# A change to a kernel

A Trainium2 kernel in Tile. Each change is traced through the code before it is run; then its result is given, and at the end why.

## The inputs

From the reference program:

~~~python
D_MODEL = 1024
BATCH = 1
SEQ = 256
DEPTH = 2
RWKV_HEADS = 8
RWKV_HEAD_DIM = 64
RWKV_WIDTH = RWKV_HEADS * RWKV_HEAD_DIM
DECAY_LORA = 64
ICLR_LORA = 64
GATE_LORA = 128
RWKV_GN_EPS = 64e-5
RWKV_COLS = 3 * RWKV_WIDTH + DECAY_LORA + ICLR_LORA + GATE_LORA
RWKV_SPLITS = (RWKV_WIDTH, 2 * RWKV_WIDTH, 3 * RWKV_WIDTH, 3 * RWKV_WIDTH + DECAY_LORA, 3 * RWKV_WIDTH + DECAY_LORA + ICLR_LORA)
NSA_Q_HEADS = 8
NSA_KV_HEADS = 2
NSA_GROUP = NSA_Q_HEADS // NSA_KV_HEADS
NSA_HEAD_DIM = 64
NSA_WIDTH = NSA_Q_HEADS * NSA_HEAD_DIM
CMP_STRIDE = 16
CMP_BLOCK = 2 * CMP_STRIDE
CMP_HIDDEN = 256
SEL_BLOCK = 64
SEL_TOPK = 16
WINDOW = 512
Q_BLOCK = 128
FORCE_SCORE = 1e4
NEG_INF = -1e30
ROPE_THETA = 500000.0
ROPE_DIM = NSA_HEAD_DIM // 4
KV_COLS = 6 * NSA_KV_HEADS * NSA_HEAD_DIM
NSA_GATE_COLS = 3 * NSA_Q_HEADS
MERGE_COLS = 2 * D_MODEL
IN_COLS = RWKV_COLS + NSA_WIDTH + KV_COLS + NSA_GATE_COLS + MERGE_COLS
N_EXPERTS = 16
N_GROUPS = 4
TOP_K = 2
D_EXPERT = 512
~~~

The reference program's inputs, by name, type and shape:

~~~text
x: float32 [1, 256, 1024]
c: float32 [1, 1024]
w_ada: float32 [2, 1024, 6144]
b_ada: float32 [2, 6144]
norm_g: float32 [2, 2, 1024]
w_in: float32 [2, 1024, 5144]
b_in: float32 [2, 5144]
rwkv_mu: float32 [2, 1792]
rwkv_w0: float32 [2, 512]
rwkv_w2: float32 [2, 64, 512]
rwkv_a0: float32 [2, 512]
rwkv_a2: float32 [2, 64, 512]
rwkv_g2: float32 [2, 128, 512]
rwkv_k_k: float32 [2, 512]
rwkv_k_a: float32 [2, 512]
rwkv_r_k: float32 [2, 8, 64]
rwkv_gn_g: float32 [2, 512]
rwkv_gn_b: float32 [2, 512]
qk_norm_g: float32 [2, 4, 64]
cmp_pos: float32 [2, 2, 32, 64]
cmp_w1: float32 [2, 2, 2048, 256]
cmp_w2: float32 [2, 2, 256, 64]
w_up_rwkv: float32 [2, 512, 1024]
w_up_nsa: float32 [2, 512, 1024]
w_out: float32 [2, 1024, 1024]
router_w: float32 [1024, 16]
router_b: float32 [16]
exp_w_gate: float32 [2, 16, 1024, 512]
exp_w_up: float32 [2, 16, 1024, 512]
exp_w_down: float32 [2, 16, 512, 1024]
~~~

## The kernel

This version passes the check below. Parts that the changes do not touch are left out, as marked.

~~~python
import itertools
import math
from contextlib import ExitStack, contextmanager
import numpy as np
import concourse.bass as bass
import concourse.tile as tile
from concourse import mybir
from concourse._compat import with_exitstack
F32 = mybir.dt.float32
F32R = mybir.dt.float32r
I32 = mybir.dt.int32
AF = mybir.ActivationFunctionType
ALU = mybir.AluOpType
AX = mybir.AxisListType
T = 256
D = 1024
L = 2
NK = D // 128
NE = 16
FIRST = (4, 5, 12, 13)
CAPS = (32,) * 5 + (64,) * 6 + (96,)
UNITS = (((0, 32), (1, 32), (2, 32), (3, 32)), ((11, 96), (4, 32)), ((5, 64), (6, 64)), ((7, 64), (8, 64)), ((9, 64), (10, 64)))
LATER = 0
PW = (1, 2, 4, 12)
STEPS = "x0 p0 x1 p1 a i0 a i1 k c0 a b x2 p2 h0 i2 a c1 x3 h1 p3 i3 a q0 z c2 c3 q1 m4 r"
K = dict(mlo=0, olo=0, at='a', pt='a', ss='v', ch=0, kp='v', bon='p', al='v', ysq='p', ya='p', yc='v', tha='p', ar='p', m='v', rsq='a', rope='p', ps=(2, 2, 2, 1, 1), mab=(0, 0, 0))
MS, MP, MQ = K["mab"]
XB = 4
SQV = 0
DUM = 0
RA_N, RB_N, RC_N, RE_N = 3, 5, 8, 2
NEG = -1e30
TINY = float(np.finfo(np.float32).tiny)
DEC = 0.5 * math.exp(-0.5)
GELU_C = math.sqrt(2.0 / math.pi)
MAGIC = float(0x5F3759DF)
V_ADA, V_NG, V_BIN, V_MU, V_W0, V_A0, V_KK, V_KA, V_RK, V_GNG, V_GNB, V_BM, V_C = (
    0, 48, 64, 78, 92, 96, 100, 104, 108, 112, 116, 120, 136)
NV = 144
C_ID, C_TRI, C_IO, C_LOW, C_KEY = 0, 128, 256, 512, 528
NC = 544
C_B64, C_SM, C_AM, C_CM, C_B8, C_LM, C_BM, C_DJ, C_RM, C_COS, C_SIN, C_CC, C_CS, C_RI, C_ST = (
    0, 128, 384, 640, 768, 896, 1088, 1096, 1104, 1360, 1376, 1392, 1400, 1408, 1410)
NR_ = 1442
R_B, R_G = 0, 1304
NR = 1304 + 256
M_WA, M_G2, M_C2, M_CP, M_WG = 0, 512, 1024, 1280, 1312
NM = 1312 + 192
def _rope(pos):
    inv = np.power(np.float32(500000.0), -np.arange(8, dtype=np.float32) * np.float32(2.0) / np.float32(16))
    ang = pos.astype(np.float32)[:, None] * inv[None, :].astype(np.float32)
    return np.cos(ang).astype(np.float32), np.sin(ang).astype(np.float32)
def _constants():
# ... lines 54 to 85 left out
    c[:32, C_CC:C_CC + 8] = np.tile(co, (2, 1))
    c[:32, C_CS:C_CS + 8] = np.tile(si, (2, 1))
# ... lines 88 to 92 left out
def tile_trunk(ctx: ExitStack, tc: tile.TileContext, a: dict, layers=L, dump=None):
    nc = tc.nc
    ve, ac, po, pe, sp = nc.vector, nc.scalar, nc.gpsimd, nc.tensor, nc.sync
    dump = dump or (lambda *x: None)
    cst = ctx.enter_context(tc.tile_pool(name="cst", bufs=1))
    ringa = ctx.enter_context(tc.tile_pool(name="ringa", bufs=RA_N, reuse_waits="tile"))
    lay = ctx.enter_context(tc.tile_pool(name="lay", bufs=1))
    tn = ctx.enter_context(tc.tile_pool(name="tn", bufs=2))
    phase = {}
    def psum_phase(name, **bufs):
        if phase:
            phase["stack"].close()
        phase["stack"] = ExitStack()
        phase["pool"] = phase["stack"].enter_context(
            tc.tile_pool(name="ps" + name, bufs=2, space=bass.MemoryType.PSUM, reuse_waits="tile"))
        phase["bufs"] = bufs
    def ps(tag):
        return phase["pool"].tile([128, 512], F32, name="ps_" + tag, tag=tag, bufs=phase["bufs"][tag])
    C = cst.tile([128, NC], F32, name="C")
    ac.dma_start(C[:, 0:128], a["cst"][:, 0:128])
    ident = C[:, C_ID:C_ID + 128]
    ones = cst.tile([128, 128], F32, name="ones")
    ve.memset(ones, 1.0)
    part32 = cst.tile([128, 1], F32, name="part32")
    ve.memset(part32, 1.0 / 32)
    mhalf = cst.tile([128, 1], F32, name="mhalf")
    ve.memset(mhalf, -0.5)
    xT = cst.tile([128, NK, T], F32, name="xT")
    rw = cst.tile([128, NK * NE + NE], F32, name="rw")
    @contextmanager
    def later(n):
        tc.cur_priority += n
        yield
        tc.cur_priority -= n
    def load(name, *idx, pool=None):
        w = (pool or ringa).tile([128, 2048], F32, name="w", tag="w")
        src = a[name]
        for i in idx:
            src = src[i]
        sp.dma_start(w, src)
        return w
    def rsqrt_n(x, n, pool, parts=128):
        it = pool.tile([128, n], I32, name="rs_i", tag=f"rs_i{n}", bufs=2)[:parts]
        h = pool.tile([128, n], F32, name="rs_h", tag=f"rs_h{n}", bufs=2)[:parts]
        t = pool.tile([128, n], F32, name="rs_t", tag=f"rs_t{n}", bufs=2)[:parts]
# ... lines 138 to 141 left out
        for i in range(3):
            ve.tensor_mul(t, y, y)
            ve.tensor_mul(t, t, h)
            y2 = pool.tile([128, n], F32, name="rs_y", tag=f"rs_y{n}_{i % 2}", bufs=2)[:parts]
# ... lines 146 to 148 left out
    def rsqrt(x, n, pool, parts=128):
        if n not in PW:
            return rsqrt_n(x, n, pool, parts)
        y = pool.tile([128, n], F32, name="rs", tag=f"rs{n}")[:parts]
        persist["pow"] = po.tensor_tensor(y, x, mhalf[:parts].to_broadcast([parts, n]), op=ALU.pow)
        return y
    ENG = {"p": po, "v": ve, "a": ac}
    def cp(e, out, x):
        if e == "a":
            ac.activation(out, x, AF.Copy)
        else:
            ENG[e].tensor_copy(out, x)
    def sqr(e, out, x):
        if e == "a":
            ac.activation(out, x, AF.Square)
        else:
            ENG[e].tensor_mul(out, x, x)
    def bc(ap, shape):
        return ap.to_broadcast(shape)
    def load_vec(l, e=ac):
        v = lay.tile([128, NV], F32, name="vec", tag="vec", bufs=2)
        e.dma_start(v, a["vec"][l])
        return v
    def ada_begin(v):
        cs = lay.tile([128, NK], F32, name="cs", tag="cs")
        ac.activation(cs, v[:, V_C:V_C + 8], AF.Tanh, scale=0.5)
        ve.tensor_scalar(cs, cs, 0.5, 0.5, op0=ALU.mult, op1=ALU.add)
        ve.tensor_mul(cs, cs, v[:, V_C:V_C + 8])
        return cs
    def ada_piece(l, ci, mod, v, crow, pool):
        for j in range(4):
            w = pool.tile([128, D], F32, name="wa", tag="wa")
            sp.dma_start(w, a["ada"][l, ci, j // 2, :, (j % 2) * D:(j % 2) * D + D])
            o = 4 * ci + j
            ve.tensor_tensor_reduce(w, w, crow, 1.0, 0.0, op0=ALU.mult, op1=ALU.add, accum_out=mod[:, o:o + 1])
        ve.tensor_add(mod[:, ci * 4:ci * 4 + 4], mod[:, ci * 4:ci * 4 + 4], v[:, V_ADA + ci * 4:V_ADA + ci * 4 + 4])
    def sumsq(p, d, sq):
        ac.activation(sq, xT[:, d, :], AF.Square)
        j = 32 * (d % 4)
        pe.matmul(p[j:j + 32, 0:T], lhsT=ones[:, 0:32], rhs=sq, start=(d < 4), stop=(d >= 4), skip_group_check=True)
    def sumsq_end(p, r):
        ac.activation(r, p[:, 0:T], AF.Copy)
        p = ps("tr")
        for tt in range(2):
            pe.matmul(p[:, tt:tt + 1], lhsT=r[:, tt * 128:tt * 128 + 128], rhs=part32, start=True, stop=True)
        return p
    def norm_rs(p):
        ms = tn.tile([128, 2], F32, name="ms", tag="ms")
        ve.tensor_scalar(ms, p[:, 0:2], 1.0 / D, 1e-6, op0=ALU.mult, op1=ALU.add)
        return rsqrt(ms, 2, tn)
    def norm_gain(v, which, mod, sc0):
        G = tn.tile([128, NK], F32, name="ng", tag="ng")
        for i in (0, 4):
            o = V_NG + 8 * which + i
            ve.scalar_tensor_tensor(G[:, i:i + 4], mod[:, sc0 + i:sc0 + i + 4], 1.0, v[:, o:o + 4], op0=ALU.add, op1=ALU.mult)
        return G
    def rs_rows(rs):
        pr = ps("tr")
        for tt in range(2):
            pe.matmul(pr[:, tt * 128:tt * 128 + 128], lhsT=rs[:, tt:tt + 1].to_broadcast([128, 128]), rhs=ident,
                      start=True, stop=True)
        return pr
    def norm_apply(h2, pr, G, mod, sh0, room):
        for k in range(NK):
            t = room[k // 4][:, k % 4]
            sh = mod[:, sh0 + k:sh0 + k + 1]
            ve.scalar_tensor_tensor(t, xT[:, k, :], G[:, k:k + 1], pr[:, 0:T], op0=ALU.mult, op1=ALU.mult)
            ac.activation(h2[0][:, k, :], t, AF.Identity, bias=sh)
            ve.scalar_tensor_tensor(h2[1][:, k, :], t, sh, h2[0][:, k, :].bitcast(F32), op0=ALU.add, op1=ALU.subtract)
    def split(hi, lo, x, e=ve):
        ac.activation(hi, x, AF.Copy)
        e.tensor_sub(lo, x, hi.bitcast(F32))
    def split_w(pool, w, e=ve):
        wh, wl = [pool.tile([128, NK, 128], F32R, name=f"w2{i}", tag=f"w2{i}") for i in range(2)]
        split(wh, wl, w, e)
        return wh, wl
    def mm3(out, w2, x2, ks=range(NK)):
        for j in range(2):
            for k in ks:
                for i in range(2 - j):
                    pe.matmul(out, lhsT=w2[i][:, k, :], rhs=x2[j][:, k, :], start=(k == ks[0] and not (i or j)),
                              stop=(k == ks[-1] and j == 1), skip_group_check=True)
    persist = {}
    psum_phase("A0", **dict(zip(("mm", "tr", "rw", "sq", "rc"), K["ps"])))
    v = load_vec(0, sp)
    sp.dma_start(xT, a["x"])
    cs = ada_begin(v)
    mod = lay.tile([128, 48], F32, name="mod", tag="mod", bufs=2)
    with tc.tile_pool(name="start", bufs=8, reuse_waits="tile") as start:
        csx = start.tile([128, NK, 32], F32, name="csx", tag="csx", bufs=1)
        ve.tensor_copy(csx, bc(cs.unsqueeze(2), [128, NK, 32]))
        x2 = start.tile([128, NK, T], F32, name="x2", tag="x2", bufs=1)
        ac.activation(x2, xT, AF.Square)
        sq = start.tile([128, T], F32, name="sq", tag="sq", bufs=1)
        ve.tensor_reduce(sq, x2.rearrange("p k t -> p t k"), axis=AX.X, op=ALU.add)
        pss = ps("sq")
        for tt in range(2):
            pe.matmul(pss[:, tt:tt + 1], lhsT=sq[:, tt * 128:tt * 128 + 128], rhs=ones[:, 0:1], start=True, stop=True)
        persist["pr"] = rs_rows(norm_rs(pss))
        for ci in (2, 0, 3, 1):
            p = ps("mm")
            for r in range(2):
                w = load("ada0", ci, r, pool=start)
                for j in range(4):
                    pe.matmul(p[32 * j:32 * j + 32, :], lhsT=csx[:, 4 * r + j], rhs=w[:, 512 * j:512 * j + 512],
                              start=(r == 0), stop=(r == 1), skip_group_check=True)
            rows_ = start.tile([128, 512], F32, name="adar", tag="adar", bufs=2)
            ac.activation(rows_, p, AF.Copy)
            p = ps("rw")
            for j in range(4):
                pe.matmul(p[:, j:j + 1], lhsT=rows_[:, 128 * j:128 * j + 128], rhs=part32, start=True, stop=True)
            ve.tensor_add(mod[:, ci * 4:ci * 4 + 4], p[:, 0:4], v[:, V_ADA + ci * 4:V_ADA + ci * 4 + 4])
    persist["mod"], persist["vec"] = mod, v
    ve.tensor_copy(C[0:1, 128:129], mod[0:1, 0:1])
    sp.dma_start(C[:, 128:], a["cst"][:, 128:NC])
    for l in range(layers):
        mod, v = persist["mod"], persist["vec"]
        persist["pow0"] = persist["pow"]
        todo = [(l, ci, mod, v) for ci in range(4, 12)]
        if l + 1 < layers:
            mod2, v2 = lay.tile([128, 48], F32, name="mod", tag="mod", bufs=2), load_vec(l + 1)
            persist["mod"], persist["vec"] = mod2, v2
            todo += [(l + 1, ci, mod2, v2) for ci in range(4)]
        def pair(name, pool):
            return [pool.tile([128, NK, T], F32R, name=f"{name}{i}", tag=f"{name}{i}") for i in range(2)]
        h2 = pair("h2", lay)
        P = ExitStack()
        adp = P.enter_context(tc.tile_pool(name=f"adp{l}", bufs=2, reuse_waits="tile"))
        wk = P.enter_context(tc.tile_pool(name=f"wk{l}", bufs=1, reuse_waits="tile"))
        wsp = P.enter_context(tc.tile_pool(name=f"wsp{l}", bufs=2, reuse_waits="tile"))
        def parts(k, n):
            return [wsp.tile([128, 1024], F32R, name=f"w2{i}", tag=f"w2{i}")[:, 0:k * n].rearrange("p (k n) -> p k n", k=k)
                    for i in range(2)]
        R = lay.tile([128, NR_], F32, name="R", tag="R")
# ... lines 283 to 285 left out
        row = wk.tile([128, NR], F32, name="row")
        mis = wk.tile([128, NM], F32, name="mis")
# ... lines 288 to 292 left out
        hv = wk.tile([128, 8], F32, name="hv")
        ve.tensor_scalar(hv, v[:, V_W0:V_W0 + 8], 0.5, None, op0=ALU.mult)
        hka = wk.tile([128, 8], F32, name="hka")
        ve.tensor_scalar(hka[:, 0:4], v[:, V_KA:V_KA + 4], 0.5, None, op0=ALU.mult)
        ve.tensor_scalar(hka[:, 4:8], v[:, V_KA:V_KA + 4], -0.5, 1.0, op0=ALU.mult, op1=ALU.add)
        omu = wk.tile([128, 28], F32, name="omu")
        ve.tensor_scalar(omu[:, 0:14], v[:, V_MU:V_MU + 14], -1.0, 1.0, op0=ALU.mult, op1=ALU.add)
        ve.tensor_mul(omu[:, 14:28], omu[:, 0:14], v[:, V_BIN:V_BIN + 14])
        hbm = wk.tile([128, 16], F32, name="hbm")
        ve.tensor_scalar(hbm, v[:, V_BM:V_BM + 16], 0.5, None, op0=ALU.mult)
        yaT = wk.tile([128, 4, T], F32, name="yaT")
        win = persist.pop("win", {})
        def wcol(ci, l=l, win=win):
            if ci not in win:
                win[ci] = load("win", l, ci).rearrange("p (k n) -> p k n", k=4 if 8 <= ci < 12 else NK)
            return win[ci]
        NA = ExitStack()
        nka = NA.enter_context(tc.tile_pool(name=f"nka{l}", bufs=1, reuse_waits="tile", side="right"))
        RP = ExitStack()
        rk3 = RP.enter_context(tc.tile_pool(name=f"ri{l}", bufs=1, reuse_waits="tile", side="right"))
        rk2 = RP.enter_context(tc.tile_pool(name=f"rk{l}", bufs=1, reuse_waits="tile", side="right"))
        RQ = ExitStack()
        rk1 = RQ.enter_context(tc.tile_pool(name=f"rp{l}", bufs=1, reuse_waits="tile"))
        def rt(shape, name, bufs=1, dt=F32):
            return (rk3 if name in ("Xs", "TT", "Tm", "Al") else rk2).tile([128] + shape, dt, name=name, tag=name, bufs=bufs)
        def rp(shape, name, bufs=1, dt=F32):
            return rk1.tile([128] + shape, dt, name=name, tag=name, bufs=bufs)
# ... lines 320 to 338 left out
        crow = lay.tile([128, D], F32, name="crow", tag="crow")
# ... lines 340 to 346 left out
        TL = rp([T], "TL")
# ... lines 348 to 366 left out
        def channels(p):
            cols = [((2 + 3 * p + i) // 2, 128 * ((2 + 3 * p + i) % 2)) for i in range(3)]
            xr, xk, xv = rp([T], "xr", XB), rp([T], "xk", XB), rp([T], "xv", XB)
            proj(cols[0], p, xr)
            proj(cols[1], 4 + p, xk)
            proj(cols[2], 8 + p, xv)
            xs[p] = xr, xk, xv
        def prep(p):
# ... lines 375 to 389 left out
            GP = rt([4, 65], "GP", 2)
# ... lines 391 to 420 left out
            BK = rp([4, 128], "BK", 1)
# ... lines 422 to 424 left out
            AR, AT, RB = ARs[p % 2], ATs[p % 2], RBs[p % 2]
# ... lines 426 to 441 left out
            SC = rt([4, 256], "SC", 2)
# ... lines 443 to 455 left out
            UV = rt([4, 128], "UV", 2)
# ... lines 457 to 466 left out
        def inverse(p, AR, AT, RB, SC, UV, bkt, GP, gT, bon):
            heads = [slice(64 * h, 64 * h + 64) for h in range(2)]
            def products(p, x, y):
                for c in range(4):
                    for s in heads:
                        pe.matmul(p[s, c * 64:c * 64 + 64], lhsT=x[s, c, :], rhs=y(s, c), start=True, stop=True,
                                  skip_group_check=True)
                return p[:, 0:256].rearrange("p (c n) -> p c n", c=4)
            def turned(x):
                p = products(ps("rw"), x, lambda s, c: ident[s, s])
                y = rt([4, 64], "Tm", 2)
                ac.activation(y, p, AF.Copy)
                return y
# ... lines 480 to 489 left out
            AB = rt([8, 4, 8], "AB", 1)
            ac.activation(AB.rearrange("p s c t -> p (s c t)"), pab[:, 0:256], AF.Copy)
            X = rt([4, 8], "X", 2)
# ... lines 493 to 497 left out
            TT = rt([4, 64], "TT", 2)
# ... lines 499 to 501 left out
            for li in range(3):
# ... lines 503 to 510 left out
                TT = TTn
# ... lines 512 to 514 left out
        def chain(p, TTd, AR, AT, RB, SC, UV, bkt, GP, gT, bon):
            S = None
            pRY, pUS = ps("sq"), ps("rc")
            pR, pY = pRY[:, 0:256], pRY[:, 256:512]
            for c in range(4):
# ... lines 520 to 561 left out
                if c < 3:
                    S = Sn
# ... lines 564 to 587 left out
        def ada_step():
            if todo:
                ada_piece(*todo.pop(0), crow, adp)
        merged = iter(range(16))
        def merges(n):
            for j in itertools.islice(merged, n):
                w = wcol(12 + j // 2)
                p = ps("mm")
                w2 = parts(NK, 128)
                split(*w2, w[:, :, 128 * (j % 2):128 * (j % 2) + 128])
                mm3(p[:, 0:T], w2, h2)
                ac.activation(mth[:, j, :], p[:, 0:T], AF.Tanh, scale=0.5, bias=hbm[:, j:j + 1])
        def nt(shape, name, bufs=1, dt=F32, pool=None):
            return (pool or nka).tile([128] + shape, dt, name=name, tag=name, bufs=bufs)
        QK = nt([2, 12, 64], "QK")
        KC = nt([2, 256], "KC")
        VS = nt([2, 2, 128], "VS")
        GT = nt([2, 24], "GT")
        def tok(p, w2, k0, kn, n):
            for tt in range(2):
                for k in range(k0, k0 + kn):
                    for i, j in ((0, 0), (1, 0), (0, 1)):
                        pe.matmul(p[tt][:, 0:n], lhsT=h2[j][:, k, tt * 128:tt * 128 + 128], rhs=w2[i][:, k - k0, :],
                                  start=(k == 0 and not (i or j)), stop=(k == NK - 1 and j == 1), skip_group_check=True)
        def rows2(o, n):
            return row[:, o:o + n].unsqueeze(1).to_broadcast([128, 2, n])
# ... lines 614 to 616 left out
        KCZ = nt([2, 32], "KCZ")
        VC = nt([4, 64], "VC")
# ... lines 619 to 638 left out
        def compressed():
            p = [ps("mm") for _ in range(2)]
            for k0, kn in ((0, 3), (3, 3), (6, 2)):
                w2 = parts(kn, 280)
                split(w2[0][:, :, 0:256], w2[1][:, :, 0:256], wcol(7)[:, k0:k0 + kn])
                split(w2[0][:, :, 256:280], w2[1][:, :, 256:280], wgt[:, k0:k0 + kn])
                tok(p, w2, k0, kn, 280)
            for tt in range(2):
                ve.tensor_add(KC[:, tt], p[tt][:, 0:256], row[:, R_B:R_B + 256])
                ve.tensor_add(GT[:, tt], p[tt][:, 256:280], row[:, R_B + 1280:R_B + 1304])
            ac.activation(GT, GT, AF.Tanh, scale=0.5)
            ve.tensor_scalar(GT, GT, 0.5, 0.5, op0=ALU.mult, op1=ALU.add)
        def blocks():
            for i in range(2):
# ... lines 653 to 661 left out
                for g in range(2):
                    for q in range(2):
                        src = kv4[64 * g:64 * g + 64, :, :, q]
                        e = ve if q == 0 else po
                        e.tensor_copy(blk[64 * q:64 * q + 64, 0:8, g, 0:15], src[:, :, 0:15])
                        e.tensor_copy(blk[64 * q:64 * q + 64, 8:16, g, 0:15], src[:, :, 1:16])
                ve.tensor_add(blk[:, :, :, 0:15], blk[:, :, :, 0:15],
                              cpos[:, i, :].unsqueeze(2).unsqueeze(3).to_broadcast([128, 16, 2, 15]))
        def project(j):
# ... lines 671 to 676 left out
            for tt in range(2):
                if j:
                    ve.tensor_add(QK[:, tt, 0:8].rearrange("p h d -> p (h d)"), p[tt], rb)
                else:
                    p4, r4 = [x.rearrange("p (b i n) -> p b i n", b=2, i=2) for x in (p[tt], rb)]
                    ve.tensor_add(QK[:, tt, 8:12].rearrange("p (b g) d -> p b (g d)", b=2), p4[:, :, 0], r4[:, :, 0])
                    ve.tensor_add(VS[:, tt], p4[:, :, 1], r4[:, :, 1])
        def hidden_rows(i):
            blk = blks[i]
            wc = [load("cmp", l, i, r).rearrange("p (k n) -> p k n", k=8) for r in range(2)]
            ph = ps("mm")
            for k in range(4):
# ... lines 689 to 740 left out
        for step in STEPS.split():
            n = int(step[1:]) if step[1:] else 0
            if step[0] == "a":
                ada_step()
            elif step[0] == "x":
                channels(n)
            elif step[0] == "p":
# ... lines 748 to 752 left out
                if n == 3:
                    RQ.close()
                    mg = P.enter_context(tc.tile_pool(name=f"mg{l}", bufs=1, reuse_waits="tile"))
                    mth = mg.tile([128, 16, T], F32, name="mth")
                    ybT = mg.tile([128, 4, T], F32, name="ybT")
# ... lines 758 to 777 left out
        NP = ExitStack()
        nkb = NP.enter_context(tc.tile_pool(name=f"nkb{l}", bufs=1, reuse_waits="tile", side="right"))
        def nt(shape, name, bufs=1, dt=F32):
            return nkb.tile([128] + shape, dt, name=name, tag=name, bufs=bufs)
        KZ = nt([2, 2, T], "KZ")
# ... lines 783 to 818 left out
        for g in range(2):
            E = []
            for qt in range(2):
                n = 128 * (qt + 1)
                S_ = nt([4, 2, n], f"S{qt}", 2)
                mx = nt([4, 2], "mx", 2)
                am = R[:, C_AM + 128:C_AM + 256] if qt == 0 else R[:, C_AM:C_AM + 256]
                for r in range(4):
                    h = 4 * g + r
                    p = ps("rw" if r % 2 else "tr")
                    p3 = p[:, 0:2 * n].rearrange("p (b k) -> p b k", b=2)
                    s = slice(64 * (h % 2), 64 * (h % 2) + 64)
# ... lines 831 to 844 left out
                for r in range(4):
                    for b in range(2):
                        if K["ss"] == "a" or (K["ss"] == "x" and b):
                            ac.activation(S_[:, r, b, 0:n], S_[:, r, b, 0:n], AF.Copy, scale=sm_[:, r, b:b + 1])
                        else:
                            ve.tensor_scalar(S_[:, r, b, 0:n], S_[:, r, b, 0:n], sm_[:, r, b:b + 1], None, op0=ALU.mult)
                E.append(S_)
            for hp in range(2):
# ... lines 853 to 855 left out
                for i in range(2):
                    r = 2 * hp + i
                    PT = PTs[:, 768 * i:768 * i + 768].rearrange("p (b n) -> p b n", b=2)
                    for b in range(2):
                        p = ps("rw" if b else "tr")
                        pe.transpose(p[:, 0:128], E[0][:, r, b, 0:128], ident)
                        pe.transpose(p[:, 128:256], E[1][:, r, b, 0:128], ident)
                        pe.transpose(p[:, 256:384], E[1][:, r, b, 128:256], ident)
                        cp("a" if b else K["pt"], PT[:, b, :], p[:, 0:384])
                    pts.append(PT)
                po_ = ps("rc")
# ... lines 867 to 884 left out
        E_ = ExitStack()
        ringb = E_.enter_context(tc.tile_pool(name=f"ringb{l}", bufs=RB_N, reuse_waits="tile", side="right"))
        bg = E_.enter_context(tc.tile_pool(name=f"bg{l}", bufs=1, reuse_waits="tile", side="right"))
        U = ExitStack()
        wsu = U.enter_context(tc.tile_pool(name=f"wsu{l}", bufs=2, reuse_waits="tile", side="right"))
        mx_ = P.enter_context(tc.tile_pool(name=f"mx{l}", bufs=1, reuse_waits="tile"))
        y2, m2 = pair("y2", mx_), pair("h2", lay)
        gmh = tn.tile([128, NK], F32, name="gmh", tag="gmh")
        ve.tensor_scalar(gmh, mod[:, 16:24], 0.5, None, op0=ALU.mult)
        wu = [load("up", l, i, pool=ringb).rearrange("p (k n) -> p k n", k=4) for i in range(4)]
        wo = [load("wout", l, q, pool=ringb).rearrange("p (k n) -> p k n", k=NK) for q in range(4)]
        units = [[(FIRST[0], 64), (FIRST[1], 64)], [(FIRST[2], 64), (FIRST[3], 64)]]
        units += [[(("s", q), n) for q, n in u] for u in UNITS]
        chunks = [(e, m, r) for u in units for m in range(3) for r in range(2) for e, n in u]
        loaded, places_, done = {}, {}, [0]
        slots = []
        def expert(e):
            if isinstance(e, int):
                return e
            if e not in places_:
                q = e[1]
                places_[e] = nc.values_load(order[0:1, q:q + 1], engines=(mybir.EngineType.SP,), min_val=0, max_val=NE - 1)
            return places_[e]
        def fetch(n=0):
            done[0] += n
            while len(loaded) < min(done[0] + len(slots), len(chunks)):
                i = len(loaded)
                e, m, r = chunks[i]
                w = slots[i % len(slots)].tile([128, 2048], F32, name="w", tag="w")
                sp.dma_start(w, a["exp"][l, expert(e), m, r])
                loaded[chunks[i]] = w
        for k in range(4):
            split(y2[0][:, k, :], y2[1][:, k, :], yaT[:, k, :])
            split(y2[0][:, 4 + k, :], y2[1][:, 4 + k, :], ybT[:, k, :])
        for j in range(NK):
            p = ps("mm")
            w2 = [wsu.tile([128, NK, 128], F32R, name=f"w2{i}", tag=f"w2{i}") for i in range(2)]
            for i in range(2):
                ks = slice(4 * i, 4 * i + 4)
                split(w2[0][:, ks], w2[1][:, ks], wu[2 * (j // 4) + i][:, :, (j % 4) * 128:(j % 4) * 128 + 128])
                mm3(p[:, i * 256:i * 256 + 256], w2, y2, range(4 * i, 4 * i + 4))
            ms_ = wsp.tile([128, 1024], F32, name="ms_", tag="w20")
# ... lines 927 to 932 left out
        ringc = E_.enter_context(tc.tile_pool(name=f"ringc{l}", bufs=RC_N, reuse_waits="tile"))
        slots += [ringa] * RA_N + [ringc] * RC_N + [ringb] * RB_N
        fetch()
        G2 = lay.tile([128, NK], F32, name="G2", tag="G2")
        ve.scalar_tensor_tensor(G2, mod[:, 32:40], 1.0, v[:, V_NG + 8:V_NG + 16], op0=ALU.add, op1=ALU.mult)
        hb = lay.tile([128, 1408], F32, name="hb", tag="R")
# ... lines 939 to 942 left out
        ht = bg.tile([128, 2, D], F32, name="ht", tag="ht")
# ... lines 944 to 947 left out
        lg = tn.tile([128, 128], F32, name="lg", tag="nt1")
# ... lines 949 to 951 left out
        lb = lay.tile([128, 16], F32, name="lb", tag="lb")
        ac.activation(lb, pl[:, 0:16], AF.Copy)
        ss = tn.tile([128, 2, 4], F32, name="ss", tag="ss")
        for d in range(NK):
            w = wo[d // 2]
            p = ps("mm")
            mm3(p[:, 0:T], split_w(wsu, w[:, :, (d % 2) * 128:(d % 2) * 128 + 128], po if K["olo"] and d % K["olo"] == 2 else ve), m2)
            ve.scalar_tensor_tensor(xT[:, d, :], p[:, 0:T], gmh[:, d:d + 1], xT[:, d, :], op0=ALU.mult, op1=ALU.add)
            if d % 2:
# ... lines 961 to 965 left out
                junk = [tn.tile([128, T], F32, name="nt1", tag="nt1") for _ in range(2)]
                ac.activation(junk[0], p[:, 0:256], AF.Square, accum_out=ss[:, 0, d // 2:d // 2 + 1])
                if SQV:
                    ve.tensor_copy(junk[1], p[:, 256:512])
                    ve.tensor_tensor_reduce(junk[1], junk[1], p[:, 256:512], 1.0, 0.0, op0=ALU.mult, op1=ALU.add,
                                        accum_out=ss[:, 1, d // 2:d // 2 + 1])
                else:
                    ac.activation(junk[1], p[:, 256:512], AF.Square, accum_out=ss[:, 1, d // 2:d // 2 + 1])
                ac.activation(ht[:, :, d * 128 - 128:d * 128 + 128], p.rearrange("p (a n) -> p a n", a=2), AF.Copy)
            for tt in range(2):
                pe.matmul(pL[:, 16 * tt:16 * tt + 16], lhsT=xT[:, d, tt * 128:tt * 128 + 128], rhs=rwg[:, d, :],
                          start=(d == 0 and tt == 0), stop=(d == NK - 1), skip_group_check=True)
        U.close()
        dump(f"xm{l}", xT)
        mo = E_.enter_context(tc.tile_pool(name=f"mo{l}", bufs=1, reuse_waits="tile"))
        def mt(shape, name, bufs=1, dt=F32):
            return mo.tile([128] + shape, dt, name=name, tag=name, bufs=bufs)
        gfh = mt([NK], "gfh")
        ve.tensor_scalar(gfh, mod[:, 40:48], 0.5, None, op0=ALU.mult)
        ms = tn.tile([128, 2], F32, name="ms", tag="ms")
# ... lines 986 to 1008 left out
        def ranks(x, m, name):
            xi, xj = x.unsqueeze(3).to_broadcast([128, m, 4, 4]), x.unsqueeze(2).to_broadcast([128, m, 4, 4])
            o = 32 * (m - 2)
            gt, eq = [scr[:, o + i * 16 * m:o + (i + 1) * 16 * m].rearrange("p (m i j) -> p m i j", m=m, i=4) for i in range(2)]
            ve.tensor_tensor(gt, xj, xi, op=ALU.is_gt)
            ve.tensor_tensor(eq, xj, xi, op=ALU.is_equal)
            low = C[:, C_LOW:C_LOW + 16].rearrange("p (i j) -> p i j", i=4).unsqueeze(1).to_broadcast([128, m, 4, 4])
            ve.tensor_mul(eq, eq, low)
            ve.tensor_add(gt, gt, eq)
            r = hs[:, 384 + 8 * (m - 2):384 + 8 * (m - 2) + 4 * m].rearrange("p (m i) -> p m i", i=4)
            ve.tensor_reduce(r, gt, axis=AX.X, op=ALU.add)
            return r
# ... lines 1021 to 1027 left out
        def low_part(q):
            for tt in range(2):
                ve.scalar_tensor_tensor(htl[:, tt, 256 * q:256 * q + 256], ht[:, tt, 256 * q:256 * q + 256], rs[:, tt:tt + 1],
                                        hth[:, tt, 256 * q:256 * q + 256].bitcast(F32), op0=ALU.mult, op1=ALU.subtract)
# ... lines 1032 to 1053 left out
        ys = lay.tile([128, 2, 512], F32R, name="ys", tag="crow")
        xeA = mt([NK, T], "xeA")
        xeB = bg.tile([128, 2, D], F32, name="xeB", tag="ht").rearrange("p a n -> p (a n)").rearrange("p (k t) -> p k t", k=NK)
        xes = [xeA, xeB]
        iota = C[:, C_IO:C_IO + 256]
        def gather(OH, xe, n=T):
            for kq in range(4):
                p = ps("rw")
                for k in range(2):
                    kk_ = 2 * kq + k
                    for i, h in enumerate((hth, htl)):
                        for tt in range(2):
                            pe.matmul(p[:, k * 256:k * 256 + n], lhsT=h[:, tt, kk_ * 128:kk_ * 128 + 128], rhs=OH[:, tt, 0:n],
                                      start=(i == 0 and tt == 0), stop=(i == 1 and tt == 1), skip_group_check=True)
                for k in range(2):
                    kk_ = 2 * kq + k
                    ac.activation(xe[:, kk_, 0:n], p[:, k * 256:k * 256 + n], AF.Identity, scale=G2[:, kk_:kk_ + 1],
                                  bias=mod[:, 24 + kk_:25 + kk_])
        def first(x, i):
            return x.rearrange("p t (a e) -> p t a e", a=2)[:, :, i, 4:6]
        def blocks_of(i):
            if i < 2:
                return [(first(rkp, i), first(wt, i), 2, 64)]
            u = UNITS[i - 2]
            if len({n for _, n in u}) == 1:
                q, n = u[0]
                return [(srt[:, 0:2, q:q + len(u)], srt[:, 2:4, q:q + len(u)], len(u), n)]
            return [(srt[:, 0:2, q:q + 1], srt[:, 2:4, q:q + 1], 1, n) for q, n in u]
        OHs = {}
        def pick(us, xe, then=None):
            OH = mt([2, 256], "OH", 1, F32R)
            o = 0
            for i in us:
                OHs[i] = OH[:, :, o:o + 128]
                for rk, _, m, n in blocks_of(i):
                    out = OH[:, :, o:o + m * n].rearrange("p t (e s) -> p t e s", e=m)
                    made = ve.tensor_tensor(out, iota[:, 0:n].unsqueeze(1).unsqueeze(1).to_broadcast([128, 2, m, n]),
                                            rk.unsqueeze(3).to_broadcast([128, 2, m, n]), op=ALU.is_equal)
                    o += m * n
            if then:
                with tc.issue_after(made.ins):
                    then()
            gather(OH, xe, o)
        def spread(OW, sw, put):
            pw = ps("tr")
            for tt in range(2):
                pe.transpose(pw[:, tt * 128:tt * 128 + 128], OW[:, tt], ident)
            if sw is not None:
                ve.tensor_reduce(sw, pw[:, 0:T], axis=AX.X, op=ALU.add)
            for out, sl in put:
                ve.tensor_scalar(out, pw[sl, 0:T], 0.0, None, op0=ALU.is_gt)
        def prepare(i):
            OW = mt([2, 128], "OW")
            o = 0
            for _, w, m, n in blocks_of(i):
                ve.tensor_mul(OW[:, :, o:o + m * n].rearrange("p t (e s) -> p t e s", e=m),
                              OHs[i][:, :, o:o + m * n].bitcast(F32).rearrange("p t (e s) -> p t e s", e=m),
                              w.unsqueeze(3).to_broadcast([128, 2, m, n]))
                o += m * n
            spread(OW, sws[i % 2], ((ohTs[i % 2], slice(0, 128)),))
        def gated(p_g, p_u, sw, h):
            for i in range(2):
                o = slice(256 * i, 256 * i + 256)
                ac.activation(h[:, o], p_g[:, o], AF.Tanh, scale=0.5)
                ve.scalar_tensor_tensor(h[:, o], h[:, o], 1.0, p_g[:, o], op0=ALU.add, op1=ALU.mult)
                ve.scalar_tensor_tensor(h[:, o], p_u[:, o], sw, h[:, o], op0=ALU.mult, op1=ALU.mult)
        def turn(h, parts, hsT):
            for i in range(2):
                p = ps("tr")
                for f in range(2):
                    pe.transpose(p[:, f * parts:f * parts + parts], h[:, 256 * i + f * 128:256 * i + f * 128 + 128],
                                 ident[0:parts, 0:parts])
                ac.activation(hsT[:, 2 * i:2 * i + 2].rearrange("p f s -> p (f s)"), p[:, 0:2 * parts], AF.Copy)
        def scatter(p, cols, pss=None, store=False):
            split(ys[:, 0], ys[:, 1], p)
            for j in range(0, len(cols), 2):
                p = ps("rw")
                for i, (d, o, ohT) in enumerate(cols[j:j + 2]):
# ... lines 1132 to 1141 left out
        def lanes(i):
            o = 0
            for e, n in units[i]:
                for w in (64,) if n == 64 else (32,) * (n // 32):
                    yield e, o, w
                    o += w
        def hidden(i):
            xe = xes[(i // 2) % 2]
            pg, pu = ps("mm"), ps("mm")
            for m, p in ((0, pg), (1, pu)):
                for r in range(2):
                    for k in range(4 * r, 4 * r + 4):
                        for e, o, n in lanes(i):
                            w = loaded[e, m, r].rearrange("p (k n) -> p k n", k=4)
                            x = 128 * (i % 2) + o
                            mm = pe.matmul(p[o:o + n, :], lhsT=xe[:, k, x:x + n], rhs=w[:, k % 4, :],
                                           start=(k == 0), stop=(k == NK - 1), skip_group_check=True)
                    fetch(len(units[i]))
                if behind:
                    with tc.issue_after(mm.ins):
                        behind.pop(0)()
            gated(pg, pu, sws[i % 2], hs)
        def down(i, hsT):
            p2 = [ps("mm"), ps("mm")]
            for r in range(2):
                for g, n in itertools.product(range(2), repeat=2):
                    for e, o, m in lanes(i):
                        w = loaded[e, 2, r].rearrange("p (k n) -> p k n", k=2)
                        pe.matmul(p2[n][o:o + m, :], lhsT=hsT[:, 2 * r + g, o:o + m],
                                  rhs=w[:, g, n * 512:n * 512 + 512], start=(r + g == 0), stop=(r + g == 2), skip_group_check=True)
                fetch(len(units[i]))
            return p2
        lo, hi = slice(0, 64), slice(64, 128)
        def rest(xe):
            with tc.If(nc.values_load(over[0:1, 0:1], min_val=0, max_val=4 * NE) > 0):
                rounds = nc.values_load(over[0:1, 0:1], min_val=0, max_val=4 * NE)
                rk2 = mt([2, 16], "rk2")
                ve.tensor_sub(rk2, rkp, cap.unsqueeze(1).to_broadcast([128, 2, 16]))
                with tc.For_i(0, rounds, 1):
                    key, one = hx[:, 0:16], hx[:, 16:32]
                    ve.scalar_tensor_tensor(key, left, 16.0, iota[:, 0:16], op0=ALU.mult, op1=ALU.add)
                    ve.tensor_reduce(hx[:, 32:33], key, axis=AX.X, op=ALU.max)
                    ve.tensor_scalar(one, key, hx[:, 32:33], None, op0=ALU.is_equal)
                    ve.tensor_mul(key, one, iota[:, 0:16])
                    ve.tensor_reduce(hx[:, 33:34], key, axis=AX.X, op=ALU.add)
                    number = mt([1], "number", dt=I32)
                    ve.tensor_copy(number, hx[:, 33:34])
                    e = nc.values_load(number[0:1, 0:1], engines=(mybir.EngineType.SP,), min_val=0, max_val=NE - 1)
                    wl = {(m, r): load("exp", l, e, m, r, pool=ringb if m or r else ringe) for m in range(3) for r in range(2)}
                    rw2 = hx[:, 64:128].rearrange("p (x t e) -> p x t e", x=2, t=2)
                    ve.tensor_mul(rw2[:, 0], rk2, one.unsqueeze(1).to_broadcast([128, 2, 16]))
                    ve.tensor_mul(rw2[:, 1], wt, one.unsqueeze(1).to_broadcast([128, 2, 16]))
                    mine = hx[:, 40:44].rearrange("p (x t) -> p x t", x=2)
                    ve.tensor_reduce(mine, rw2, axis=AX.X, op=ALU.add)
                    ve.scalar_tensor_tensor(left, one, -64.0, left, op0=ALU.mult, op1=ALU.add)
                    ve.scalar_tensor_tensor(rk2, one.unsqueeze(1).to_broadcast([128, 2, 16]), -64.0, rk2, op0=ALU.mult, op1=ALU.add)
                    OH = mt([2, 256], "OH", 1, F32R)
                    OW = scr[:, 0:256].rearrange("p (a s) -> p a s", a=2)
                    for tt in range(2):
                        ve.tensor_scalar(OH[:, tt, 0:64], iota[:, 0:64], mine[:, 0, tt:tt + 1], None, op0=ALU.is_equal)
                        for i in range(2):
                            ve.tensor_scalar(OW[:, tt, 64 * i:64 * i + 64], iota[:, 0:64], mine[:, 0, tt:tt + 1],
                                             mine[:, 1, tt:tt + 1], op0=ALU.is_equal, op1=ALU.mult)
                    gather(OH, xe, 64)
                    ohTx = mt([2, T], "OH", 1, F32R)
                    po.memset(ohTx.bitcast(F32), 0.0)
                    spread(OW, sws[2], ((ohTx[lo, 0], lo), (ohTx[hi, 1], hi)))
                    p = ps("mm")
                    for k in range(NK):
                        for m in range(2):
                            w = wl[m, k // 4].rearrange("p (k n) -> p k n", k=4)
                            pe.matmul(p[64 * m:64 * m + 64, :], lhsT=xe[:, k, 0:64], rhs=w[:, k % 4, :],
                                      start=(k == 0), stop=(k == NK - 1), skip_group_check=True)
                    gated(p[0:64], p[64:128], sws[2][0:64], scr[0:64])
                    turn(scr[0:64], 64, hsTs[1])
                    p = ps("mm")
                    for f in range(4):
                        w = wl[2, f // 2].rearrange("p (k n) -> p k n", k=2)
                        for m in range(2):
                            pe.matmul(p[64 * m:64 * m + 64, :], lhsT=hsTs[1][:, f, :], rhs=w[:, f % 2, 512 * m:512 * m + 512],
                                      start=(f == 0), stop=(f == 3), skip_group_check=True)
                    scatter(p, [(d, 128 * (d % 4), ohTx[:, d // 4]) for d in range(NK)])
# ... lines 1224 to 1253 left out
        ringe = E_.enter_context(tc.tile_pool(name=f"ringe{l}", bufs=RE_N, reuse_waits="tile"))
        slots += [ringe] * RE_N
        fetch()
        pick((0, 1), xes[0], lambda: [low_part(q) for q in range(1, 4)])
        prepare(0)
        sort()
        behind = []
        for i in range(len(units)):
            last = i == len(units) - 1
            hidden(i)
            if last:
                if l + 1 < layers:
                    persist["win"] = {ci: load("win", l + 1, ci).rearrange("p (k n) -> p k n", k=NK) for ci in range(RA_N - 1)}
                rest(xes[1 - (i // 2) % 2])
            turn(hs, 128, hsTs[0])
            p2 = down(i, hsTs[0])
            if last and l + 1 < layers:
                persist["win"][RA_N - 1] = load("win", l + 1, RA_N - 1).rearrange("p (k n) -> p k n", k=NK)
            if not last:
                if i % 2:
                    pick([j for j in (i + 1, i + 2) if j < len(units)], xes[((i + 1) // 2) % 2])
                prepare(i + 1)
            pss = ps("mm") if last and l + 1 < layers else None
            def half(n, i=i, p2=p2, pss=pss, store=last and l + 1 == layers):
                scatter(p2[n], [(d, 128 * (d % 4), ohTs[i % 2]) for d in range(4 * n, 4 * n + 4)], pss, store)
            behind += [lambda n=n, h=half: h(n) for n in range(2)]
            if last:
                while behind:
                    behind.pop(0)()
            if pss is not None:
                persist["rs"] = norm_rs(sumsq_end(pss, xes[0][:, 0, :]))
        E_.close()
        if l + 1 < layers:
            psum_phase(f"A{l + 1}", **dict(zip(("mm", "tr", "rw", "sq", "rc"), K["ps"])))
            persist["pr"] = rs_rows(persist["rs"])
        dump(f"xo{l}", xT)
    phase["stack"].close()
def _layout(inp):
# ... lines 1292 to 1294 left out
    def col(v, n):
        return v.reshape(n, 128).T
    vec, rows, mis, win, cmpw, up, out = [], [], [], [], [], [], []
    for l in range(L):
        b = f["b_in"][l]
# ... lines 1300 to 1311 left out
        cols += [w[:, 2304:3072], w[:, 1792:2304], w[:, 3096:].reshape(D, 2, 8, 128).transpose(0, 2, 1, 3).reshape(D, 2048)]
        wl = np.concatenate(cols, axis=1)
        narrow = wl.reshape(NK, 128, 20, 256).transpose(2, 1, 0, 3).reshape(20, 128, 2048)
        wide = wl[:, 2048:3072].reshape(2, 4, 128, 2, 512).transpose(3, 0, 2, 1, 4).reshape(4, 128, 2048)
        win.append(np.concatenate([narrow[:8], wide, narrow[12:]]))
        mis.append(np.concatenate([
            np.concatenate([f["rwkv_w2"][l], f["rwkv_a2"][l]], axis=0), f["rwkv_g2"][l],
# ... lines 1319 to 1324 left out
        out.append(f["w_out"][l].reshape(NK, 128, 4, 256).transpose(2, 1, 0, 3).reshape(4, 128, 2048))
    r["vec"], r["row"], r["mis"], r["win"] = (np.stack(z) for z in (vec, rows, mis, win))
    r["cmp"], r["up"], r["out"] = (np.stack(z) for z in (cmpw, up, out))
    r["ada0"] = f["w_ada"][0, :, 0:2048].reshape(2, 4, 128, 4, 512).transpose(3, 0, 2, 1, 4).reshape(4, 2, 128, 2048)
    r["ada"] = f["w_ada"].reshape(L, D, 12, 2, 2, 128).transpose(0, 2, 3, 5, 4, 1).reshape(L, 12, 2, 128, 2048)
    r["c"] = f["c"]
    r["router"] = np.concatenate([f["router_w"].reshape(NK, 128, NE).transpose(1, 0, 2).reshape(128, NK * NE),
                                  np.broadcast_to(f["router_b"], (128, NE))], axis=1)
    r["exp"] = np.stack([f["exp_w_gate"].reshape(L, NE, 2, 4, 128, 512).transpose(0, 1, 2, 4, 3, 5).reshape(L, NE, 2, 128, 2048),
                         f["exp_w_up"].reshape(L, NE, 2, 4, 128, 512).transpose(0, 1, 2, 4, 3, 5).reshape(L, NE, 2, 128, 2048),
                         f["exp_w_down"].reshape(L, NE, 2, 2, 128, D).transpose(0, 1, 2, 4, 3, 5).reshape(L, NE, 2, 128, 2048)],
# ... lines 1336 to 1338 left out
def kernel(**inputs):
# ... lines 1340 to 1343 left out
    a = {k[3:]: nc.dram_tensor(k, v.shape, mybir.dt.from_np(v.dtype), kind="ExternalInput").ap() for k, v in arrays.items()}
    w_out = a.pop("out")
    a["wout"] = w_out
    a["out"] = nc.dram_tensor("y", (128, NK, T), F32, kind="ExternalOutput").ap()
# ... lines 1348 to 1353 left out
~~~

## The check

Each version is built for the chip and then run in the instruction-level simulator with its race detector on. The run must end, and the outputs must be finite and agree with the reference within bounds. A version can fail by a data race, a semaphore race, a deadlock, NaN or inf, wrong values, a read of memory that it has not written, or a refusal by the build. The simulator fills memory that was never written with NaN and refuses most reads of bytes that still belong to an earlier tile. Tile gives a tile its slot at its first write; tiles of one tag take their slots in the order in which the code first writes them, while other ready work may be reordered; a deadlock over slots is found when the kernel is built.

## Change 1, to the kernel above

~~~diff
--- before.py
+++ after.py
@@ -19,7 +19,7 @@
 NE = 16
 FIRST = (4, 5, 12, 13)
 CAPS = (32,) * 5 + (64,) * 6 + (96,)
-UNITS = (((0, 32), (1, 32), (2, 32), (3, 32)), ((11, 96), (4, 32)), ((5, 64), (6, 64)), ((7, 64), (8, 64)), ((9, 64), (10, 64)))
+UNITS = (((11, 96), (4, 32)), ((5, 64), (6, 64)), ((7, 64), (8, 64)), ((9, 64), (10, 64)), ((0, 32), (1, 32), (2, 32), (3, 32)))
 LATER = 0
 PW = (1, 2, 4, 12)
 STEPS = "x0 p0 x1 p1 a i0 a i1 k c0 a b x2 p2 h0 i2 a c1 x3 h1 p3 i3 a q0 z c2 c3 q1 m4 r"
@@ -910,7 +910,8 @@
             while len(loaded) < min(done[0] + len(slots), len(chunks)):
                 i = len(loaded)
                 e, m, r = chunks[i]
-                w = slots[i % len(slots)].tile([128, 2048], F32, name="w", tag="w")
+                late = len(chunks) - len(chunks) % len(slots)
+                w = slots[i % len(slots) if i < late else RA_N + i - late].tile([128, 2048], F32, name="w", tag="w")
                 sp.dma_start(w, a["exp"][l, expert(e), m, r])
                 loaded[chunks[i]] = w
         for k in range(4):
@@ -1187,7 +1188,7 @@
                     number = mt([1], "number", dt=I32)
                     ve.tensor_copy(number, hx[:, 33:34])
                     e = nc.values_load(number[0:1, 0:1], engines=(mybir.EngineType.SP,), min_val=0, max_val=NE - 1)
-                    wl = {(m, r): load("exp", l, e, m, r, pool=ringb if m or r else ringe) for m in range(3) for r in range(2)}
+                    wl = {(m, r): load("exp", l, e, m, r, pool=ringb if m or r else ringc) for m in range(3) for r in range(2)}
                     rw2 = hx[:, 64:128].rearrange("p (x t e) -> p x t e", x=2, t=2)
                     ve.tensor_mul(rw2[:, 0], rk2, one.unsqueeze(1).to_broadcast([128, 2, 16]))
                     ve.tensor_mul(rw2[:, 1], wt, one.unsqueeze(1).to_broadcast([128, 2, 16]))
@@ -1263,12 +1264,10 @@
             hidden(i)
             if last:
                 if l + 1 < layers:
-                    persist["win"] = {ci: load("win", l + 1, ci).rearrange("p (k n) -> p k n", k=NK) for ci in range(RA_N - 1)}
+                    persist["win"] = {ci: load("win", l + 1, ci).rearrange("p (k n) -> p k n", k=NK) for ci in range(RA_N)}
                 rest(xes[1 - (i // 2) % 2])
             turn(hs, 128, hsTs[0])
             p2 = down(i, hsTs[0])
-            if last and l + 1 < layers:
-                persist["win"][RA_N - 1] = load("win", l + 1, RA_N - 1).rearrange("p (k n) -> p k n", k=NK)
             if not last:
                 if i % 2:
                     pick([j for j in (i + 1, i + 2) if j < len(units)], xes[((i + 1) // 2) % 2])
~~~

### Trace

1. Hunks.
 - `UNITS`: the four-expert unit moves from index 2 to index 6 of `units`. It touches `chunks`, `blocks_of`, `lanes`, `pick`, and the indices `sws[i % 2]`, `ohTs[i % 2]`, `xes[...]`.
 - `fetch`: adds `late`; the tail chunks take pool `slots[RA_N + i - late]`, tag `w`.
 - `rest`: the (0, 0) weight comes from `ringc` instead of `ringe`.
 - Last unit: three `win` loads from `ringa` before `rest`; the later third load is removed.

2. Counts. `units` has 2+2+2+2+2+2+4 = 16 experts, six chunks each, so 96 chunks. At the first `fetch()`, slots are 3 + 8 + 5 = 16 and 96 % 16 = 0, so `late` is 96 and chunks 0..15 take slots 0..15. After `slots += [ringe] * RE_N` there are 18 and `late` = 96 - 6 = 90. Chunks 16 and 17 go to `ringe`, 18 to slot 0. Chunks 90..95 take entries 3..8, all in `ringc` (entries 3..10). No index is out of range.

3. Middle trip. Chunk 36 takes entry 0 and is asked for once `done` exceeds 18. The condition `done[0] + len(slots)` places each ordinary reuse after the reads of the chunk 18 earlier. The change leaves this alone for chunks below 90.

4. Last trip. Unit 6 owns 72..95: m0r0 is 72..75, m0r1 76..79, m1r0 80..83, m1r1 84..87, m2r0 88..91, m2r1 92..95. The fifth round puts 72..74 in `ringa`, 75..82 in `ringc`, 83..87 in `ringb`, 88 and 89 in `ringe`. After m0r0, `done` is 76 and 90..93 are requested; after m0r1, `done` is 80 and 94, 95 follow.

5. Does 91 overwrite 76, or block its reader? `ringc` is full when 91..93 are requested, and 76..78 are read only in the following m0r1 trip. A slot is given at first write and released after all accessors of the earlier tile. So the DMA of 91 waits for a release by m0r1 matmuls. Those need only 76..79, loaded earlier, and `xe`; nothing there needs 91. Chunk 95 likewise waits for 80, read in m1r0, whose weights 80..83 are resident. The waits run one way. Requests ahead of code-order readers also occur at `wu = [...]` followed by `wo = [...]`: eight tiles in five `ringb` slots before any reader. No cycle closes.

6. Does SP stall something the matmuls need? By the time 91 heads the SP queue, all chunks through 90 precede it, so m0r1 and m1 have their weights. The values loaded for the last four experts were needed already at 72..75, long after `sort()`. No register load of an expert number for `units` lies behind the stalled DMA.

7. Slots inside `rest`. `ringe` still holds 88 and 89, which `down` reads after `rest`; taking (0, 0) there would find no free slot. The changed line takes `ringc`: 14 tiles have passed through it by then, six live (90..95), two (81, 82) already consumed by m1r0. One load per round fits. The five others take `ringb`, whose 83..87 were all consumed in `hidden`. Each round's readers release before the next round.

8. The `win` loads. `ringa` holds 72..74, consumed in m0r0, and no tail chunk enters it. All three slots free before the three loads `range(RA_N)`. Keys 0, 1, 2 match what existed before, with `k=NK` valid below 8. Removing the later load loses no producer.

9. Reordered units in `pick`. `pick((2, 3))` builds 96 + 32 columns, then 2 x 64: 256 in total. `pick((6,))`, called at i = 5, builds 4 x 32 = 128 in `xes[1]`; `hidden(6)` reads `xes[1]` at x = o in 0..127. `rest` receives `xes[0]`, last read by `hidden(5)`. Offsets in `prepare` follow the same blocks.

10. PSUM rows. `lanes(2)` yields 32-wide pieces at 0, 32, 64 and 96; `lanes(6)` yields four at the same offsets. The Trainium skill's PSUM page makes the clearing by a first matmul per bank and 32-partition quadrant, and each lane writes whole quadrants. So `start` in one lane clears no neighbour's bits. The two 64-wide lanes also own disjoint quadrants.

11. Ranks. Each q keeps its capacity n, and `expert` reads `order` at the same q. The body of `sort` is left out; the printed lines index by q, not by unit position. The order of adds into the residual changes only rounding.

12. Forecast: a pass. The riskiest access is chunk 91 written into a `ringc` slot before the code reaches the matmuls of 76..78; the release depending on all accessors orders it, and `hidden` at m0r1 frees it unaided. The slot for `rest` closes through 81 and 82.

Verdict before the run: it passes the check (chance of passing: 86 in 100).

### Result

The version passed the check. It also gave the right result on a Trainium2 chip.

## Why change 1 passed

A near version deadlocked:

~~~text
DeadlockException: Deadlock detected!
Tile R_5755 (needed by I-5846, InstDMACopy from kernel.py::337) is waiting for a slot of tag 'R' (without tag= or offset=, a tile's tag is its name) of pool 'lay' (bufs=1); all of that tag's slots are held by hb_3777.
Tile w_5487 (needed by I-5441, BassTileConditionalBlock from kernel.py::1177) is waiting for a slot of tag 'w' (without tag= or offset=, a tile's tag is its name) of pool 'ringe0' (bufs=2); all of that tag's slots are held by w_5248, w_5250.
[cut]
~~~

From that version to this one:

~~~diff
--- before.py
+++ after.py
@@ -1189,5 +1189,5 @@
                     ve.tensor_copy(number, hx[:, 33:34])
                     e = nc.values_load(number[0:1, 0:1], engines=(mybir.EngineType.SP,), min_val=0, max_val=NE - 1)
-                    wl = {(m, r): load("exp", l, e, m, r, pool=ringb if m or r else ringe) for m in range(3) for r in range(2)}
+                    wl = {(m, r): load("exp", l, e, m, r, pool=ringb if m or r else ringc) for m in range(3) for r in range(2)}
                     rw2 = hx[:, 64:128].rearrange("p (x t e) -> p x t e", x=2, t=2)
                     ve.tensor_mul(rw2[:, 0], rk2, one.unsqueeze(1).to_broadcast([128, 2, 16]))
~~~

The place most likely to break was the weight slots held across `rest`. With the four-expert unit last, its chunks are 72..95. Chunks 88 and 89, the `m` = 2, `r` = 0 weights of two experts, fill both `ringe` slots, and `down` reads them only after `rest(...)` in code order. A load from `ringe` inside `rest` would need one of those slots.

The near version did that. Its message has the conditional block waiting for tag `w` of `ringe0` (`bufs=2`), all held by `w_5248` and `w_5250`, likely 88 and 89. `down` likely cannot go first: its `ps("mm")` tiles come after those of `rest`. The wait of `R` on `hb` likely follows from this.

The line now says `ringb if m or r else ringc`. The `fetch` hunk sends 90..95 into `ringc`, over the slots of 75..80. The slots of 81 and 82 remain, and both are consumed in `hidden` before `rest`. The other five loads fit `ringb`, whose 83..87 are also consumed by then.

The deciding rule, from the message and Tile's slot behaviour: a tile needed inside the block must not wait for a slot whose reader comes after it and cannot go first. The version passed the simulator and gave the right result on a chip.

The trace in hindsight. Step 7 decided it: it saw `ringe` held by 88 and 89 until `down`, and closed the risk with 81 and 82 in `ringc`. The near version's deadlock confirms the first part, and this version's pass the second.

One number there is false: "14 tiles have passed through it by then". `ringc` had received five rounds of eight (3..10, 21..28, 39..46, 57..64, 75..82) and then 90..95, so 46; 14 counts only the last two groups. The conclusion stands.

Step 12 ranked chunk 91 as riskiest, although the failure one line away lies in `rest`. Step 11 rested partly on the left-out body of `sort`; the pass settles that doubt for this input. Steps 4, 5 and 9 recount correctly.

To carry over. When work units are reordered over a shared ring of slots, list which chunks stay live across a conditional block that comes before their reader, and check that each load inside the block draws on a pool with a slot already consumed.
